# A change to a kernel

A Trainium2 kernel in Tile for eight cores. Each change is traced through the code before it is run; then its result is given, and at the end why.

## The inputs

From the reference program:

~~~python
D_MODEL = 1024
BATCH = 1
SEQ = 512
DEPTH = 2
N_A_LAYERS = DEPTH // 2
N_B_LAYERS = DEPTH - N_A_LAYERS
D_SSM = D_MODEL
SSM_GROUP = 16
N_GROUPS = D_SSM // SSM_GROUP
STATE = 64
N_HEADS = 16
HEAD_DIM = 64
D_ATT = N_HEADS * HEAD_DIM
D_FF = 2816
CONV_W = 3
Q_BLOCK = 128
EPS = 1e-6
DT_MIN = 1e-3
DT_MAX = 1e-1
kernel_name = "yoco_s5_stickbreaking_convffn"
_drawn_inputs = setup_float32
def setup_float32(seed: int = 0) -> dict:
    key = jax.random.key(0)
    ks = jax.random.split(key, 24)
    f32 = jnp.float32
    nrm = lambda k, shape, s: jax.random.normal(k, shape, f32) * s
    n_idx = jnp.arange(STATE, dtype=f32)
    return {
        "x": jax.random.normal(ks[0], (BATCH, SEQ, D_MODEL), f32),
        "norm_mix": 1.0 + nrm(ks[1], (DEPTH, D_MODEL), 0.02),
        "norm_ffn": 1.0 + nrm(ks[2], (DEPTH, D_MODEL), 0.02),
        "norm_kv": 1.0 + nrm(ks[3], (D_MODEL,), 0.02),
        "norm_final": 1.0 + nrm(ks[4], (D_MODEL,), 0.02),
        "ssm_w_in": nrm(ks[5], (N_A_LAYERS, D_MODEL, D_SSM), D_MODEL ** -0.5),
        "ssm_a_re": -0.5 * jnp.exp(nrm(ks[6], (N_A_LAYERS, N_GROUPS, STATE), 0.05)),
        "ssm_a_im": math.pi * n_idx + nrm(ks[7], (N_A_LAYERS, N_GROUPS, STATE), 0.01),
        "ssm_log_dt": jax.random.uniform(ks[8], (N_A_LAYERS, N_GROUPS), f32,
                                         minval=math.log(DT_MIN), maxval=math.log(DT_MAX)),
        "ssm_b_re": nrm(ks[9], (N_A_LAYERS, N_GROUPS, STATE, SSM_GROUP), (2 * SSM_GROUP) ** -0.5),
        "ssm_b_im": nrm(ks[10], (N_A_LAYERS, N_GROUPS, STATE, SSM_GROUP), (2 * SSM_GROUP) ** -0.5),
        "ssm_c_re": nrm(ks[11], (N_A_LAYERS, N_GROUPS, SSM_GROUP, STATE), (2 * STATE) ** -0.5),
        "ssm_c_im": nrm(ks[12], (N_A_LAYERS, N_GROUPS, SSM_GROUP, STATE), (2 * STATE) ** -0.5),
        "ssm_d": nrm(ks[13], (N_A_LAYERS, N_GROUPS, SSM_GROUP), 1.0),
        "ssm_w_glu": nrm(ks[14], (N_A_LAYERS, D_SSM, 2 * D_MODEL), D_SSM ** -0.5),
        "kv_w": nrm(ks[15], (D_MODEL, 2 * D_ATT), D_MODEL ** -0.5),
        "attn_w_q": nrm(ks[16], (N_B_LAYERS, D_MODEL, D_ATT), D_MODEL ** -0.5),
        "attn_w_o": nrm(ks[17], (N_B_LAYERS, D_ATT, D_MODEL), D_ATT ** -0.5),
        "ffn_w_up": nrm(ks[18], (DEPTH, D_MODEL, 2 * D_FF), D_MODEL ** -0.5),
        "ffn_conv_w": nrm(ks[19], (DEPTH, CONV_W, 1, D_FF), CONV_W ** -0.5),
        "ffn_conv_b": nrm(ks[20], (DEPTH, D_FF), 0.01),
        "ffn_w_down": nrm(ks[21], (DEPTH, D_FF, D_MODEL), D_FF ** -0.5),
    }
def setup_float32(seed=0):
    import zlib
    import numpy as np
    out = dict(_drawn_inputs(seed))
    spreads = {}
    factors = {'norm_mix': 5.397,
     'norm_ffn': 2.792,
     'norm_kv': 5.365,
     'norm_final': 2.871,
     'ssm_a_re': 8.0,
     'ssm_b_re': 3.203,
     'ssm_b_im': 3.168,
     'ssm_c_re': 3.215,
     'ssm_c_im': 3.161,
     'ffn_conv_b': 8.0}
    for name, (base, spread) in spreads.items():
        noise = np.random.default_rng([zlib.crc32(name.encode()), seed]).standard_normal(out[name].shape)
        drawn = base * np.exp(spread * noise) if base else spread * noise
        out[name] = __import__('jax').numpy.asarray(drawn.astype(out[name].dtype))
    for name, factor in factors.items():
        out[name] = (out[name] * factor).astype(out[name].dtype)
    return out
def setup_inputs():
    return {k: jnp.asarray(v).astype(jnp.bfloat16) for k, v in setup_float32(0).items()}
~~~

## The kernel

This version passes the check below.

~~~python
import math
from contextlib import ExitStack
import numpy as np
import concourse.bass as bass
from concourse import mybir
G8 = [list(range(8))]
ACT = mybir.ActivationFunctionType
ALU = mybir.AluOpType
BF = mybir.dt.bfloat16
F32 = mybir.dt.float32
HF = mybir.dt.float16
AX8 = ("core_a", "core_b", "hbm")
TWO_PI = 6.2831845
MAGIC = 12582912.0
def input_shard_spec():
    return {
        "ssm_w_in": (None, None, AX8),
        "ssm_a_re": (None, AX8, None),
        "ssm_a_im": (None, AX8, None),
        "ssm_log_dt": (None, AX8),
        "ssm_b_re": (None, AX8, None, None),
        "ssm_b_im": (None, AX8, None, None),
        "ssm_c_re": (None, AX8, None, None),
        "ssm_c_im": (None, AX8, None, None),
        "ssm_d": (None, AX8, None),
        "attn_w_q": (None, None, AX8),
        "ffn_conv_w": (None, None, None, AX8),
        "ffn_conv_b": (None, AX8),
        "ffn_w_down": (None, AX8, None),
    }
def _consts():
    p = np.arange(128)
    ident = np.eye(128)
    bmask = (p[:, None] // 16 == p[None, :] // 16).astype(np.float32)
    tri = -(p[:, None] >= p[None, :]).astype(np.float32)
    ones = -np.ones((128, 128), np.float32)
    cm = (p[:, None] < p[None, :]).astype(np.float32)
    bm = np.where(cm > 0, 0.0, -60000.0)
    perm = np.zeros((128, 128))
    perm[p[:64] + 64, p[:64]] = 1
    perm[p[:64], p[:64] + 64] = -1
    b16 = np.concatenate([ident, bmask, perm, tri, ones, cm, bm], 1)
    b16 = b16.astype(np.float16)
    sel32 = (p[:, None] % 32 == p[None, :] % 32).astype(np.float32)
    kv = np.tile(np.arange(9)[None, :], (128, 1))
    cv = np.tile((8 * np.arange(64))[None, :], (128, 1))
    sgn = np.where(p < 64, 1.0, -1.0)[:, None]
    even = ((p // 16) % 2 == 0).astype(np.float32)[:, None]
    hpi = np.full((128, 1), math.pi / 2)
    mhalf = np.full((128, 1), -0.5)
    f32 = np.concatenate([kv, cv, sgn, -sgn, even, 1 - even, hpi, mhalf, sel32], 1)
    return b16, f32.astype(np.float32)
def kernel(tc, ins, outs):
    nc = tc.nc
    out = outs[0]
    b16_np, f32_np = _consts()
    b16_d = nc.inline_tensor(b16_np, name="cst_b16")
    f32_d = nc.inline_tensor(f32_np, name="cst_f32")
    NF = f32_np.shape[1]
    pid = nc.sync.partition_id()
    with tc.sbuf_pool(name="sb", bufs=1) as sb:
        def T(shape, dt, name, tag=None, bufs=1):
            if tag is None:
                return sb.tile(shape, dt, name=name)
            return sb.tile(shape, dt, name=name, tag=tag, bufs=bufs)
        ET = mybir.EngineType
        cur = [None, None]
        stack = ExitStack()
        def scratch(name, engines=()):
            stack.close()
            if name:
                cur[0] = stack.enter_context(tc.sbuf_pool(name=name, bufs=1, reuse_waits="tile"))
                cur[1] = stack.enter_context(tc.psum_pool(name="p" + name, bufs=1, reuse_waits="tile"))
                stack.enter_context(tc.manual_schedule(engines=set(engines)))
        scratch("sc1", (ET.Pool, ET.SP, ET.PE, ET.DVE, ET.Activation))
        def S(shape, dt, name, tag=None, bufs=1):
            if tag is None:
                return cur[0].tile(shape, dt, name=name)
            return cur[0].tile(shape, dt, name=name, tag=tag, bufs=bufs)
        def PS(tag, shape=(128, 512), dt=F32, bufs=None):
            return cur[1].tile(list(shape), dt, name=tag, tag=tag, bufs=bufs or {"mm": 6, "acc": 2, "tr": 2, "b4": 1}[tag])
        V, A, P, TE, SY = nc.vector, nc.scalar, nc.gpsimd, nc.tensor, nc.sync
        cf = T([128, NF], F32, "cf")
        cb = T([128, 896], HF, "cb")
        x0 = T([64, 1024], BF, "x0")
        ldt = T([128, 8], BF, "ldt")
        rowsA, rowsN, rowsB = T([16, 128], BF, "rowsA"), T([16, 128], BF, "rowsN"), T([8, 128], BF, "rowsB")
        bst = T([128, 2, 8, 16], BF, "bst")
        cnat = T([128, 192], BF, "cnat")
        win = T([128, 8, 128], BF, "win")
        dcol = T([128, 1], BF, "dcol")
        crow = T([8, 352], BF, "crow")
        wglu = T([128, 8, 2048], BF, "wglu")
        xr = [T([128, 256], BF, f"xr{h}") for h in range(2)]
        wup = [T([128, 8, 2, 352], BF, f"wup{l}") for l in range(2)]
        wdn = [T([128, 3, 1024], BF, f"wdn{l}") for l in range(2)]
        wq = T([128, 8, 128], BF, "wq")
        wkv = T([128, 8, 2, 128], BF, "wkv")
        wo = T([128, 8, 1024], BF, "wo")
        gfin = T([128, 256], BF, "gfin")
        gnf = [T([128, 256], BF, f"gnf{l}") for l in range(2)]
        warm = T([128, 1], F32, "warm")
        V.memset(warm[:], 0.0)
        CA = [S([128, 9, 4, 48], HF, f"CA{i}") for i in range(2)]
        mm_ = [S([128, 8, 64], HF, f"m{i}") for i in range(2)]
        rho = S([128, 8, 64], F32, "rho")
        V.memset(rho[:, :, 0:1], 0.0)
        for i in range(2):
            V.memset(CA[i][:, :, :, 16:32], 0.0)
            V.memset(mm_[i][:, :, 0:1], 0.0)
        A.dma_start(out=rowsA[0:8, :], in_=ins["ssm_a_re"][0].unsqueeze(1).to_broadcast([8, 2, 64]))
        A.dma_start(out=rowsA[8:16, :], in_=ins["ssm_a_im"][0].unsqueeze(1).to_broadcast([8, 2, 64]))
        A.activation(warm[:], warm[:], ACT.Exp)
        P.dma_start(out=cb[:, 0:384], in_=b16_d[:, 0:384])
        P.dma_start(out=ldt[:], in_=ins["ssm_log_dt"][:, :].to_broadcast([128, 8]))
        for h in range(2):
            SY.dma_start(out=x0[32 * h:32 * h + 32, :], in_=ins["x"][0, bass.ds(pid * 32 + 256 * h, 32), :])
        P.dma_start(out=cf[:, 0:79], in_=f32_d[:, 0:79])
        P.dma_start(out=rowsN[:], in_=ins["norm_mix"].rearrange("l (k c) -> (l k) c", c=128))
        bre = ins["ssm_b_re"][0].rearrange("g p h -> p g h")
        bim = ins["ssm_b_im"][0].rearrange("g p h -> p g h")
        P.dma_start(out=cnat[:, 0:64], in_=ins["ssm_c_re"][0].rearrange("g h p -> (g h) p"))
        P.dma_start(out=cnat[:, 64:128], in_=ins["ssm_c_im"][0].rearrange("g h p -> (g h) p"))
        bld = [(bst[0:64, 0], bre), (bst[64:128, 0], bim), (bst[0:64, 1], bim), (bst[64:128, 1], bre)]
        wsrc = ins["ssm_w_in"][0].rearrange("(k p) c -> p k c", p=128)
        for k in range(0, 8, 4):
            SY.dma_start(out=win[:, k:k + 4, :], in_=wsrc[:, k:k + 4, :])
            SY.dma_start(out=bld[k // 2][0], in_=bld[k // 2][1])
            SY.dma_start(out=bld[k // 2 + 1][0], in_=bld[k // 2 + 1][1])
        def load_glu(k, c, n):
            return SY.dma_start(out=wglu[:, k, c:c + n], in_=ins["ssm_w_glu"][0, 128 * k:128 * k + 128, c:c + n])
        for i in range(3):
            load_glu(i // 2, 1024 * (i % 2), 1024)
        def after(d, gate):
            tc.add_manual_dep(d.ins, gate, mybir.DependencyInfo(mybir.DependencyClass.Sync, mybir.DependencyReason.DATA), reason="keeps the queue free for an exchange")
        def load_rest(gate):
            d = SY.dma_start(out=rowsB[0:8, :], in_=ins["norm_kv"].rearrange("(k c) -> k c", c=128))
            after(d, gate)
            SY.dma_start(out=crow[0:6, :], in_=ins["ffn_conv_w"].rearrange("l t o c -> (l t o) c"))
            SY.dma_start(out=crow[6:8, :], in_=ins["ffn_conv_b"][:, :])
            SY.dma_start(out=dcol[:], in_=ins["ssm_d"][0].rearrange("g h -> (g h)").unsqueeze(1))
            load_glu(1, 1024, 1024)
            for k in range(2, 8):
                load_glu(k, 0, 1024)
                load_glu(k, 1024, 1024)
            for h in range(2):
                for j in range(4):
                    SY.dma_start(out=xr[h][32 * j:32 * j + 32, :],
                                 in_=ins["x"][0, bass.ds(pid * 32 + 256 * h, 32), 256 * j:256 * j + 256])
            def load_row(dst, src, eng=SY):
                for j in range(4):
                    eng.dma_start(out=dst[32 * j:32 * j + 32, :], in_=src[256 * j:256 * j + 256].unsqueeze(0).to_broadcast([32, 256]))
            def load_up(l, v, gate=None):
                src = ins["ffn_w_up"][l].rearrange("(k p) c -> p k c", p=128)
                for k, n in ((0, 2), (2, 1), (3, 2), (5, 1), (6, 2)):
                    d = SY.dma_start(out=wup[l][:, k:k + n, v, :], in_=src[:, k:k + n, bass.ds(pid * 352 + 2816 * v, 352)])
                    if gate is not None:
                        after(d, gate)
                        gate = None
            def load_down(l, gate=None):
                for i in range(3):
                    n = 128 if i < 2 else 96
                    for c in range(0, 1024, 512):
                        d = SY.dma_start(out=wdn[l][0:n, i, c:c + 512], in_=ins["ffn_w_down"][l, 128 * i:128 * i + n, c:c + 512])
                        if gate is not None:
                            after(d, gate)
                            gate = None
            load_up(0, 0)
            load_up(0, 1)
            load_down(0)
            kvs = ins["kv_w"].rearrange("(k p) c -> p k c", p=128)
            qsrc = ins["attn_w_q"][0].rearrange("(k p) c -> p k c", p=128)
            for k in range(0, 8, 2):
                SY.dma_start(out=wq[:, k:k + 2, :], in_=qsrc[:, k:k + 2, :])
                SY.dma_start(out=wkv[:, k:k + 2, 0, :], in_=kvs[:, k:k + 2, bass.ds(pid * 128, 128)])
                SY.dma_start(out=wkv[:, k:k + 2, 1, :], in_=kvs[:, k:k + 2, bass.ds(pid * 128 + 1024, 128)])
            SY.dma_start(out=cb[:, 384:896], in_=b16_d[:, 384:896])
            for k in range(8):
                for c in range(0, 1024, 512):
                    SY.dma_start(out=wo[:, k, c:c + 512], in_=ins["attn_w_o"][0, 128 * k:128 * k + 128, c:c + 512])
            return load_row, load_up, load_down
        ident, bmask, perm, tri, mones, cmask, bneg = (cb[:, 128 * i:128 * i + 128] for i in range(7))
        kvec, cvec, sel32 = cf[:, 0:9], cf[:, 9:73], cf[:, 79:207]
        sgn, nsgn, mev, mod_, hpi, mhalf = (cf[:, 73 + i:74 + i] for i in range(6))
        def allgather(src, name, n, tag=None, dt=HF, stream=None):
            dst = S([128, 8, n], dt, name, tag, 3)
            with tc.collective(replica_groups=G8, shared_outs=[dst[:]], sems=1, stream=stream) as cc:
                inc = cc.remote_dma_broadcast_einops(dst[:], src, remote_sem=cc.sems[0], repeat="R p f -> S p R f")
                cc.wait_inc(cc.sems[0], inc, acquire=[dst[:]])
            return dst
        def alltoall(src, shape, pattern, name, sizes=None, tag=None, stream=None):
            dst = S(shape, HF, name, tag, 2)
            with tc.collective(replica_groups=G8, shared_outs=[dst[:]], sems=1, stream=stream) as cc:
                inc = cc.remote_dma_broadcast_einops(dst[:], src, remote_sem=cc.sems[0], rearrange=pattern, sizes=sizes)
                cc.wait_inc(cc.sems[0], inc, acquire=[dst[:]])
            return dst
        R, RN = T([128, 16], F32, "R"), T([128, 16], F32, "RN")
        pt = PS("tr")
        TE.matmul(pt[:, 0:16], rowsA[:, :], ident[0:16, 0:16], start=True, stop=True)
        V.tensor_copy(R[:], pt[:, 0:16])
        are, aim = R[:, 0:8], R[:, 8:16]
        g_nm0, g_nm1 = RN[:, 0:8], RN[:, 8:16]
        R2 = T([128, 8], F32, "R2")
        g_kv = R2[:, 0:8]
        cwt = T([128, 3, 8], F32, "cwt")
        def late_rows():
            pt = PS("tr")
            TE.matmul(pt[:, 0:8], rowsB[:, :], ident[0:8, 0:8], start=True, stop=True)
            V.tensor_copy(R2[:], pt[:, 0:8])
            pt = PS("tr")
            for i in range(3):
                n = 128 if i < 2 else 96
                TE.matmul(pt[0:n, 8 * i:8 * i + 8], crow[:, 128 * i:128 * i + n], ident[0:8, 0:8], start=True, stop=True, skip_group_check=True)
            V.tensor_copy(cwt[:, 0:2, :], pt[:, 0:16].rearrange("p (a b) -> p a b", a=2))
            V.tensor_copy(cwt[0:96, 2, :], pt[0:96, 16:24])
        def heat(n, tag="tr"):
            wt = PS(tag)
            for _ in range(n):
                TE.matmul(wt[:, 0:384], ident, cb[:, 0:384], start=True, stop=True)
        sq, f_, am, p1, p2 = (S([128, 2, 8], F32, n) for n in ("sq", "f", "am", "p1", "p2"))
        den = S([128, 8], F32, "den")
        araim = R[:, 0:16].rearrange("p (v g) -> p v g", v=2)
        V.tensor_tensor(sq[:], araim, araim, ALU.mult)
        V.tensor_tensor(den[:], sq[:, 0], sq[:, 1], ALU.add)
        V.reciprocal(den[:], den[:])
        heat(4)
        dt_ = S([128, 8], F32, "dt_")
        A.activation(dt_[:], ldt[:], ACT.Exp)
        ar, th = S([128, 8], F32, "ar"), S([128, 8], F32, "th")
        V.scalar_tensor_tensor(th[:], aim, 1.0 / (2 * math.pi), dt_[:], op0=ALU.mult, op1=ALU.mult)
        V.tensor_tensor(ar[:], are, dt_[:], ALU.mult)
        shk, shc = [128, 9, 8], [128, 8, 64]
        angk, rdk, mag = (S(shk, F32, n) for n in ("angk", "rdk", "mag"))
        angc, rdc = S(shc, F32, "angc"), S(shc, F32, "rdc")
        kb = kvec.unsqueeze(2).to_broadcast(shk)
        ss0, jk0 = S([64, 4], F32, "ss0"), S([64, 1024], F32, "jk0")
        A.activation(jk0[:, 0:512], x0[:, 0:512], ACT.Square, accum_out=ss0[:, 0:1])
        V.tensor_tensor_reduce(jk0[:, 512:1024], x0[:, 512:1024], x0[:, 512:1024], 1.0, 1024e-6, ALU.mult, ALU.add, ss0[:, 1:2])
        V.tensor_scalar(ss0[:, 2:3], ss0[:, 0:1], ss0[:, 1:2], 1.0 / 1024, op0=ALU.add, op1=ALU.mult)
        P.tensor_tensor(ss0[:, 3:4], ss0[:, 2:3], mhalf[0:64], ALU.pow)
        rs0 = ss0[:, 3:4]
        V.tensor_tensor(mag[:], ar[:].unsqueeze(1).to_broadcast(shk), kb, ALU.mult)
        A.activation(mag[:], mag[:], ACT.Exp)
        V.tensor_tensor(angk[:], th[:].unsqueeze(1).to_broadcast(shk), kb, ALU.mult)
        V.tensor_scalar(rdk[:], angk[:], MAGIC, MAGIC, op0=ALU.add, op1=ALU.subtract)
        V.tensor_tensor(angk[:], angk[:], rdk[:], ALU.subtract)
        prn = PS("acc")
        TE.matmul(prn[:, 0:16], rowsN[:, :], ident[0:16, 0:16], start=True, stop=True)
        V.tensor_copy(RN[:], prn[:, 0:16])
        heat(3)
        def cos_sin(ang, shape, name):
            cs = S([shape[0], 2] + shape[1:], F32, "cs" + name)
            ab = S(shape, F32, "ab" + name)
            A.activation(cs[:, 1], ang[:], ACT.Sin, scale=TWO_PI)
            A.activation(ab[:], ang[:], ACT.Abs)
            A.activation(cs[:, 0], ab[:], ACT.Sin, scale=-TWO_PI, bias=hpi)
            return cs
        csk = cos_sin(angk, shk, "k")
        h0 = T([64, 1024], HF, "h0")
        V.tensor_scalar(h0[:], x0[:], rs0, None, op0=ALU.mult)
        pt = PS("tr", (128, 1024), HF)
        for b in range(8):
            TE.transpose(pt[:, 64 * b:64 * b + 64], h0[:, 128 * b:128 * b + 128], ident[0:64, 0:64])
        V.tensor_tensor(angc[:], th[:].unsqueeze(2).to_broadcast(shc), cvec.unsqueeze(1).to_broadcast(shc), ALU.mult)
        V.tensor_copy(cnat[:, 128:192], cnat[:, 0:64])
        ptc = PS("tr")
        for v in range(2):
            TE.matmul(ptc[:, 128 * v:128 * v + 128], cnat[:, 64 * v:64 * v + 128], ident, start=True, stop=True, skip_group_check=True)
        h0T = [T([128, 8, 32], HF, f"h0T{h}") for h in range(2)]
        h0g = [S([128, 8, 256], HF, f"h0g{h}") for h in range(2)]
        for h in range(2):
            gate = V.tensor_tensor(h0T[h][:], pt[:, 0:512].rearrange("p (b h t) -> p h b t", b=8, h=2)[:, h],
                                   g_nm0.unsqueeze(2).to_broadcast([128, 8, 32]), ALU.mult)
        with tc.collective(replica_groups=G8, shared_outs=[h0g[0][:], h0g[1][:]], sems=2) as cc:
            incs = [cc.remote_dma_broadcast_einops(h0g[h][:], h0T[h][:].rearrange("p k t -> p (k t)"), remote_sem=cc.sems[h],
                                                   repeat="R p f -> S p R f") for h in range(2)]
            for h in range(2):
                cc.wait_inc(cc.sems[h], incs[h], acquire=[h0g[h][:]])
        load_row, load_up, load_down = load_rest(gate.ins.name)
        V.tensor_scalar(rdc[:], angc[:], MAGIC, MAGIC, op0=ALU.add, op1=ALU.subtract)
        ARI, ARh, ARx = S([128, 2, 9, 8], F32, "ARI"), S([128, 2, 9, 8], HF, "ARh"), S([128, 2, 8, 8, 16], HF, "ARx")
        V.tensor_tensor(ARI[:], csk[:], mag[:].unsqueeze(1).to_broadcast([128, 2, 9, 8]), ALU.mult)
        V.tensor_copy(ARh[:], ARI[:])
        XYc = S([128, 2, 8, 16], HF, "XYc")
        A.copy(ARx[:, 0], ARI[:, 0, 0:8, :].unsqueeze(3).to_broadcast([128, 8, 8, 16]))
        A.activation(XYc[:, 0].rearrange("p g h -> p (g h)"), ptc[:, 0:128], ACT.Copy, scale=sgn)
        A.mul(XYc[:, 1].rearrange("p g h -> p (g h)"), ptc[:, 128:256], -1.0)
        A.copy(ARx[:, 1], ARI[:, 1, 0:8, :].unsqueeze(3).to_broadcast([128, 8, 8, 16]))
        P.tensor_tensor(angc[:], angc[:], rdc[:], ALU.subtract)
        V.tensor_scalar(bst[:, 1], bst[:, 1], nsgn, None, op0=ALU.mult)
        V.tensor_scalar(am[:, 0], ARI[:, 0, 1, :], 1.0, None, op0=ALU.subtract)
        V.tensor_copy(am[:, 1], ARI[:, 1, 1, :])
        V.tensor_tensor(p1[:], am[:], are.unsqueeze(1).to_broadcast([128, 2, 8]), ALU.mult)
        V.tensor_tensor(p2[:], am[:], aim.unsqueeze(1).to_broadcast([128, 2, 8]), ALU.mult)
        V.tensor_tensor(f_[:, 0], p1[:, 0], p2[:, 1], ALU.add)
        V.tensor_tensor(f_[:, 1], p1[:, 1], p2[:, 0], ALU.subtract)
        V.tensor_tensor(f_[:], f_[:], den[:].unsqueeze(1).to_broadcast([128, 2, 8]), ALU.mult)
        m1, m2 = (S([128, 2, 8, 16], F32, f"bm{i}") for i in range(2))
        XY = S([128, 2, 8, 16], HF, "XY")
        for mt, v in ((m1, 0), (m2, 1)):
            V.tensor_tensor(mt[:], bst[:], f_[:, v, :].unsqueeze(1).unsqueeze(3).to_broadcast([128, 2, 8, 16]), ALU.mult)
        V.tensor_tensor(XY[:, 0], m1[:, 0], m2[:, 1], ALU.add)
        V.tensor_tensor(XY[:, 1], m1[:, 1], m2[:, 0], ALU.subtract)
        def ks(a, k):
            return a.unsqueeze(1).to_broadcast([128, k, 8, 16])
        def kg(v, k):
            return ARh[:, v, 0:k, :].unsqueeze(3).to_broadcast([128, k, 8, 16])
        c1, c2 = S([128, 9, 8, 16], HF, "c1"), S([128, 9, 8, 16], HF, "c2")
        P.tensor_tensor(c1[:], ks(XYc[:, 0], 9), kg(0, 9), ALU.mult)
        P.tensor_tensor(c2[:], ks(XYc[:, 1], 9), kg(1, 9), ALU.mult)
        P.tensor_copy(rho[:, :, 1:64], mag[:, 8, :].unsqueeze(2).to_broadcast([128, 8, 63]))
        csc = cos_sin(angc, shc, "c")
        cosT, sinT = csc[:, 0], csc[:, 1]
        q1, q2, AB = (S([128, 8, 8, 16], HF, n) for n in ("q1", "q2", "AB"))
        V.tensor_tensor(q1[:], ks(XY[:, 0], 8), ARx[:, 0], ALU.mult)
        V.tensor_tensor(q2[:], ks(XY[:, 1], 8), ARx[:, 1], ALU.mult)
        V.tensor_tensor(AB[:], q1[:], q2[:], ALU.add)
        heat(6)
        us, use = S([128, 8, 64], HF, "us"), S([128, 8, 2, 64], HF, "use")
        upp = [None, None]
        def umm(h):
            upp[h] = PS("acc")
            h0v = h0g[h][:].rearrange("p r (k t) -> p k r t", k=8)
            for k in range(8):
                TE.matmul(upp[h][:, 0:256].rearrange("p (r t) -> p r t", r=8), win[:, k, :], h0v[:, k], start=(k == 0), stop=(k == 7), skip_group_check=True)
        def uview(h):
            return upp[h][:, 0:256].rearrange("p (c r) -> p r c", r=8)
        W = S([128, 8, 192], HF, "W")
        umm(0)
        umm(1)
        A.activation(use[:, :, 0, 0:32], uview(0), ACT.Copy, scale=mev)
        V.tensor_scalar(use[:, :, 1, 0:32], uview(0), mod_, None, op0=ALU.mult)
        ptw = [PS("tr", (128, 4, 128), HF) for _ in range(2)]
        for k in range(8):
            TE.transpose(ptw[k // 4][:, k % 4, :], AB[:, k].rearrange("p g h -> p (g h)"), ident)
        A.activation(use[:, :, 0, 32:64], uview(1), ACT.Copy, scale=mev)
        V.tensor_scalar(use[:, :, 1, 32:64], uview(1), mod_, None, op0=ALU.mult)
        A.copy(W[:, 0:4, 0:128], ptw[0][:])
        V.tensor_copy(W[:, 4:8, 0:128], ptw[1][:])
        V.tensor_scalar(W[:, :, 128:192], W[:, :, 0:64], -1.0, None, op0=ALU.mult)
        pB = PS("b4", (128, 4, 512))
        for v in range(2):
            for r in range(8):
                for gp in range(4):
                    o = pB[:, gp, 0:256].rearrange("p (v e c) -> p v e c", v=2, e=2)[:, v]
                    TE.matmul(o, W[32 * gp:32 * gp + 32, 7 - r, 64 * v:64 * v + 128], use[32 * gp:32 * gp + 32, r],
                              start=(r == 0), stop=(r == 7), skip_group_check=True)
        for h in range(2):
            A.copy(us[:, :, 32 * h:32 * h + 32], uview(h))
        for e in range(2):
            V.tensor_tensor(CA[0][:, :, :, 32 * e:32 * e + 16],
                            c1[:].rearrange("p k (a e) h -> p k a e h", e=2)[:, :, :, e, :],
                            c2[:].rearrange("p k (a e) h -> p k a e h", e=2)[:, :, :, e, :], ALU.add)
        Kr, Kj = S([128, 8, 128], HF, "Kr"), S([128, 9, 128], HF, "Kj")
        dcf = S([128, 1], F32, "dcf")
        V.tensor_copy(dcf[:], dcol[:])
        V.tensor_scalar(Kj[:, 8, :], ident, dcf[:], None, op0=ALU.mult)
        for half in range(2):
            pk = PS("tr", (128, 4, 4, 2, 16))
            for e in range(2):
                TE.matmul(pk[:, :, :, e, :], XY[:, 0].rearrange("p g h -> p (g h)"), CA[0][:, 4 * half:4 * half + 4, :, 32 * e:32 * e + 16],
                          start=(e == 0), stop=True, skip_group_check=True)
            A.copy(Kr[:, half * 4:half * 4 + 4, :], pk[:].rearrange("p j a e h -> p j (a e h)"))
            P.tensor_tensor(Kj[:, 4 * half:4 * half + 4, :], Kr[:, 4 * half:4 * half + 4, :], bmask.unsqueeze(1).to_broadcast([128, 4, 128]), ALU.mult)
        P.dma_start(out=cf[:, 79:207], in_=f32_d[:, 79:207])
        load_row(gnf[0], ins["norm_ffn"][0], P)
        for kk in range(0, 9, 3):
            px = PS("tr", (128, 3, 4, 2, 16))
            for e in range(2):
                TE.matmul(px[:, :, :, e, :], perm, CA[0][:, kk:kk + 3, :, 32 * e:32 * e + 16], start=(e == 0), stop=True, skip_group_check=True)
            o = CA[1][:, kk:kk + 3, :, :]
            for e in range(2):
                A.copy(o[:, :, :, 32 * e:32 * e + 16], px[:, :, :, e, :])
        gl = T([128, 1], F32, "gl")
        A.activation(gl[:], warm[:], ACT.Gelu_apprx_tanh)
        Bt, Bu, St = (S([128, 8, 64], F32, n) for n in ("Bt", "Bu", "St"))
        pv = pB[:, :, 0:256].rearrange("p g (v e c) -> p v g e c", e=2, v=2)
        for t, v, tb in ((Bt, 0, cosT), (Bu, 1, sinT)):
            V.tensor_tensor(t[:].rearrange("p (g e) c -> p g e c", e=2), pv[:, v], tb.rearrange("p (g e) c -> p g e c", e=2), ALU.mult)
        V.tensor_tensor(Bt[:], Bt[:], Bu[:], ALU.add)
        V.tensor_tensor_scan(St[:].rearrange("p g c -> p (g c)"), rho[:].rearrange("p g c -> p (g c)"),
                             Bt[:].rearrange("p g c -> p (g c)"), 0.0, ALU.mult, ALU.add)
        for i, tb in enumerate((cosT, sinT)):
            V.tensor_tensor(mm_[i][:, :, 1:64], tb[:, :, 0:63], St[:, :, 0:63], ALU.mult)
        heat(2)
        yp = PS("acc")
        ypv = yp[:].rearrange("p (r c) -> p r c", r=8)
        TE.matmul(ypv[:], Kj[:, 8, :], us[:], start=True, stop=False, skip_group_check=True)
        for j in range(8):
            TE.matmul(ypv[:, j:8, :], Kj[:, j, :], us[:, 0:8 - j, :], start=False, stop=False, skip_group_check=True)
        for i in range(2):
            for r in range(8):
                for e in range(2):
                    for gp in range(4):
                        TE.matmul(ypv[32 * gp:32 * gp + 32, r, :], CA[i][:, r + 1, gp, 16 * e:16 * e + 32],
                                  mm_[i][:, 2 * gp + e, :], start=False, stop=(i == 1 and e == 1), skip_group_check=True)
        ysb = T([128, 8, 2, 4, 8], HF, "ysb")
        for h in range(2):
            A.activation(ysb[:, :, h], yp[:].rearrange("p (r h s c) -> p h s c r", r=8, h=2, s=8)[:, h], ACT.Gelu_apprx_tanh)
        yg = T([128, 8, 64], HF, "yg")
        with tc.collective(replica_groups=G8, shared_outs=[yg[:]], sems=1, stream=1) as cc:
            inc = cc.remote_dma_broadcast_einops(yg[:], ysb[:].rearrange("p s h c r -> p s (h c r)"), remote_sem=cc.sems[0], rearrange="R p S f -> S p R f")
            cc.wait_inc(cc.sems[0], inc, acquire=[yg[:]])
        scratch("sc2", (ET.Pool, ET.SP, ET.PE, ET.DVE, ET.Activation))
        xs = [None, None]
        wqs, wks, wvs = (T([128, 8, 128], HF, n) for n in ("wqs", "wks", "wvs"))
        def fold():
            P.tensor_tensor(wqs[:], wq[:], g_nm1.unsqueeze(2).to_broadcast([128, 8, 128]), ALU.mult)
            P.tensor_tensor(wks[:], wkv[:, :, 0, :], g_kv.unsqueeze(2).to_broadcast([128, 8, 128]), ALU.mult)
            P.tensor_tensor(wvs[:], wkv[:, :, 1, :], g_kv.unsqueeze(2).to_broadcast([128, 8, 128]), ALU.mult)
        def rowpack(lhs, w, base, pz, c0):
            for k in range(8):
                for j in range(4):
                    TE.matmul(pz[32 * j:32 * j + 32, c0:c0 + 256], lhs(k), w[:, k, base + 256 * j:base + 256 * j + 256],
                              start=(k == 0), stop=(k == 7), skip_group_check=True)
        gz, sqs, hbs, hv, rss = {}, {}, {}, {}, {}
        def glu(h):
            gz[h] = PS("mm")
            for k in range(8):
                for j in range(4):
                    TE.matmul(gz[h][32 * j:32 * j + 32, :].rearrange("p (v c) -> p v c", v=2), yg[:, k, 32 * h:32 * h + 32],
                              wglu[:, k, :].rearrange("p (v c) -> p v c", v=2)[:, :, 256 * j:256 * j + 256], start=(k == 0), stop=(k == 7), skip_group_check=True)
        def glu2(h):
            z = gz[h]
            sg = T([128, 256], F32, f"sg{h}")
            A.activation(sg[:], z[:, 256:512], ACT.Tanh, scale=0.5)
            V.scalar_tensor_tensor(sg[:], sg[:], 1.0, z[:, 0:256], op0=ALU.add, op1=ALU.mult)
            x1 = T([128, 256], F32, f"x1{h}")
            V.scalar_tensor_tensor(x1[:], sg[:], 0.5, xr[h][:], op0=ALU.mult, op1=ALU.add)
            xs[h] = x1
        def nsq(h, name):
            junk = S([128, 256], HF, "junk" + name, "junk", 2)
            ss = T([128, 1], F32, "ss" + name)
            A.activation(junk[:], xs[h][:], ACT.Square, accum_out=ss[:])
            sqs[h] = ss
        def nsqv(h, name):
            junk = S([128, 256], F32, "jv" + name, "jv", 1)
            sqs[h] = ss = T([128, 1], F32, "ss" + name)
            V.tensor_tensor_reduce(junk[:], xs[h][:], xs[h][:], 1.0, 0.0, ALU.mult, ALU.add, ss[:])
        xts = {}
        def ncast(h, name, gain=None):
            xh = T([128, 256], HF, "xh" + name)
            if gain is None:
                V.tensor_copy(xh[:], xs[h][:])
            else:
                V.tensor_tensor(xh[:], xs[h][:], gain[:], ALU.mult)
            hbs[h] = xh
        def ntr(h):
            pt = PS("tr", (128, 1024), HF)
            for b in range(2):
                TE.transpose(pt[:, 128 * b:128 * b + 128], hbs[h][:, 128 * b:128 * b + 128], ident)
            xts[h] = T([128, 256], HF, f"xt{h}", f"xt{h}", 2)
            A.copy(xts[h][:], pt[:, 0:256])
        def nsel(h, name, n=32):
            pt = PS("tr")
            TE.matmul(pt[:, 0:1], sel32, sqs[h][:], start=True, stop=True)
            nt = T([128, 2], F32, "nt" + name)
            V.tensor_scalar(nt[:, 0:1], pt[:, 0:1], 1.0 / 1024, 1e-6, op0=ALU.mult, op1=ALU.add)
            P.tensor_tensor(nt[:, 1:2], nt[:, 0:1], mhalf, ALU.pow)
            rss[h] = nt[:, 1:2]
        def ngo(h, name, send=None):
            pr = PS("tr")
            TE.matmul(pr[:, 0:32], rss[h][0:32].to_broadcast([32, 128]), sel32[0:32, 0:32], start=True, stop=True)
            hT = T([128, 8, 32], HF, "hT" + name)
            V.tensor_tensor(hT[:].rearrange("p (j b) t -> p j b t", j=4), xts[h][:].rearrange("p (b j t) -> p j b t", b=2, j=4),
                            pr[:, 0:32].unsqueeze(1).unsqueeze(1).to_broadcast([128, 4, 2, 32]), ALU.mult)
            if send is None:
                g = allgather(hT[:].rearrange("p k t -> p (k t)"), "g" + name, 256, "gx", stream=h)
            else:
                g = send(hT[:].rearrange("p k t -> p (k t)"))
            hv[h] = g[:].rearrange("p r (k t) -> p r k t", k=8)
        gprev = [None] * 3
        acts, parts, rvs, sms = {}, {}, {}, {}
        gus, acs, gss, gates = {}, {}, {}, {}
        def table(func):
            A.activation(gl[:], warm[:], func)
        def upmm(l, h, i, v):
            n = 128 if i < 2 else 96
            gus[l, h, i, v] = PS("mm")
            for k in range(8):
                TE.matmul(gus[l, h, i, v][0:n, 0:256].rearrange("p (r t) -> p r t", r=8),
                          wup[l][:, k, v, 128 * i:128 * i + n], hv[h][:, :, k, :],
                          start=(k == 0), stop=(k == 7), skip_group_check=True)
        def upg(l, h, i):
            n = 128 if i < 2 else 96
            upmm(l, h, i, 0)
            gs = S([128, 258], F32, f"gs{l}{h}{i}", "gs", 6)
            if h == 0:
                V.memset(gs[0:n, 0:2], 0.0)
            else:
                V.tensor_copy(gs[0:n, 0:2], gss[l, 0, i][0:n, 256:258])
            A.copy(gs[0:n, 2:258], gus[l, h, i, 0][0:n, 0:256])
            gss[l, h, i] = gs
        def upc1(l, h, i):
            n = 128 if i < 2 else 96
            acs[l, h, i] = ac = S([128, 256], F32, f"ac{l}{h}{i}", "ac", 4)
            V.tensor_scalar(ac[0:n], gss[l, h, i][0:n, 2:258], cwt[0:n, i, 3 * l + 2:3 * l + 3], cwt[0:n, i, 6 + l:7 + l], op0=ALU.mult, op1=ALU.add)
        def upv2(l, h, i):
            n = 128 if i < 2 else 96
            gs, ac = gss[l, h, i], acs[l, h, i]
            for tap in (1, 0):
                V.scalar_tensor_tensor(ac[0:n], gs[0:n, tap:tap + 256], cwt[0:n, i, 3 * l + tap:3 * l + tap + 1], ac[0:n], op0=ALU.mult, op1=ALU.add)
        def ups(l, h, i):
            n = 128 if i < 2 else 96
            A.activation(acs[l, h, i][0:n], acs[l, h, i][0:n], ACT.Silu)
        def upc2(l, h, i):
            upv2(l, h, i)
            ups(l, h, i)
        def upc(l, h, i):
            upc1(l, h, i)
            upc2(l, h, i)
        def upm(l, h, i):
            n = 128 if i < 2 else 96
            at = S([128, 256], HF, f"at{l}{h}{i}", "at", 6)
            gates[l, h, i] = V.tensor_tensor(at[0:n].rearrange("p (a s t) -> p s a t", a=2, s=8),
                            acs[l, h, i][0:n].rearrange("p (s a t) -> p s a t", s=8, a=2),
                            gus[l, h, i, 1][0:n, 0:256].rearrange("p (s a t) -> p s a t", s=8, a=2), ALU.mult)
            acts[l, h, i] = at
        def up(l, h, i):
            upg(l, h, i)
            upmm(l, h, i, 1)
            upc(l, h, i)
            upm(l, h, i)
        def down(l, h, c, own=None):
            if own is not None:
                part = own[:].rearrange("p (j a) c -> p j a c", a=2)
            else:
                if c == 0:
                    parts[l, h] = S([128, 4, 2, 256], HF, f"part{l}{h}", "part", 2)
                part = parts[l, h][:, 2 * c:2 * c + 2]
            for a in range(2):
                pd = PS("mm")
                for i in range(3):
                    n = 128 if i < 2 else 96
                    TE.matmul(pd[:], acts[l, h, i][0:n, 128 * a:128 * a + 128],
                              wdn[l][0:n, i, 512 * c:512 * c + 512], start=(i == 0), stop=(i == 2))
                eng = V.tensor_copy if a else A.copy
                eng(part[:, :, a, :], pd[:].rearrange("p (j c) -> p j c", j=2))
        def send(l, h):
            rvs[l, h] = alltoall(parts[l, h][:].rearrange("p j a c -> p (j a c)"), [128, 8, 256], "R (S t) (q c) -> S (q t) R c",
                                 f"rv{l}{h}", sizes={"q": 8, "t": 16}, tag="rv", stream=h)
        def summ(l, h, q0=0, q1=128):
            if q0 == 0:
                sms[h] = PS("mm")
            sm = sms[h]
            for r in range(8):
                TE.matmul(sm[q0:q1, 0:256], ident[q0:q1, q0:q1], rvs[l, h][q0:q1, r, :], start=(r == 0), stop=(r == 7), skip_group_check=True)
            if q1 < 128:
                return
            if (l, h) != (1, 0):
                xsum(l, h)
        def xsum(l, h):
            sm = sms[h]
            xn = T([128, 256], F32, f"xf{l}{h}")
            gates[l, h] = V.tensor_tensor(xn[:], sm[:, 0:256], xs[h][:], ALU.add)
            xs[h] = xn
        kT = T([128, 512], HF, "kT")
        vv = T([128, 4, 128], HF, "vv")
        qTs, zs, Ls, vTs, ops, obs = {}, {}, {}, {}, {}, {}
        def proj(h, w, pz, c0):
            for k in range(8):
                TE.matmul(pz[:, c0:c0 + 256].rearrange("p (r t) -> p r t", r=8), w[:, k, :], hv[h][:, :, k, :],
                          start=(k == 0), stop=(k == 7), skip_group_check=True)
        def qproj(h):
            qp = PS("mm")
            proj(h, wqs, qp, 0)
            qTs[h] = T([128, 256], HF, f"qT{h}")
            A.mul(qTs[h][:], qp[:, 0:256], 0.125)
        def kproj(h):
            kp = PS("mm")
            proj(h, wks, kp, 0)
            V.tensor_copy(kT[:, 256 * h:256 * h + 256], kp[:, 0:256])
        def vproj(h):
            vp = PS("mm")
            proj(h, wvs, vp, 0)
            vTs[h] = T([128, 256], HF, f"vT{h}")
            A.copy(vTs[h][:], vp[:, 0:256])
        def vtr(h):
            pt = PS("tr", (128, 1024), HF)
            for a in range(2):
                TE.transpose(pt[:, 128 * a:128 * a + 128], vTs[h][:, 128 * a:128 * a + 128], ident)
            V.tensor_copy(vv[:, 2 * h:2 * h + 2, :], pt[:, 0:256].rearrange("p (a c) -> p a c", a=2))
        def diag2(ap):
            return ap.rearrange("p (b c) -> p b c", c=128)[:, 0::2, :]
        def score(h, n, q):
            z = PS("mm")
            zs[h, n, q] = z
            dg = q == h
            wd = 384 if dg else 512
            s0 = 256 * q
            kk = kT[64 * n:64 * n + 64, :]
            qq = qTs[h][64 * n:64 * n + 64, :]
            TE.matmul(z[:, 0:256], kk[:, s0:s0 + 128], qq, start=True, stop=True, skip_group_check=True)
            TE.matmul(z[:, 256:wd], kk[:, s0 + 128:s0 + 256], qq[:, 128:256] if dg else qq, start=False, stop=True, skip_group_check=True)
            nm = f"{h}{n}{q}"
            L = S([128, 512], HF, "L" + nm, "L", 6)
            A.activation(L[:, 0:wd], z[:, 0:wd], ACT.Softplus)
            Ls[h, n, q] = L
        def maskL(h, n):
            L = Ls[h, n, h]
            if True:
                V.scalar_tensor_tensor(diag2(L[:, 0:384]), diag2(L[:, 0:384]), 60000.0, cmask.unsqueeze(1).to_broadcast([128, 2, 128]), op0=ALU.min, op1=ALU.mult)
        def weigh(h, n, q):
            z, L = zs[h, n, q], Ls[h, n, q]
            dg = q == h
            wd = 384 if dg else 512
            def acc(o, w, r):
                TE.matmul(o, w, r, start=False, stop=True, skip_group_check=True)
            if dg:
                acc(diag2(z[:, 0:384]), ident, bneg.unsqueeze(1).to_broadcast([128, 2, 128]))
            acc(z[:, 0:wd], tri, L[:, 0:wd])
            if dg:
                acc(z[:, 128:256], mones, L[:, 256:384])
            else:
                acc(z[:, 0:256], mones, L[:, 256:512])
                L1 = Ls[h, n, 1]
                acc(z[:].rearrange("p (e t) -> p e t", e=2), mones, L1[:, 0:256].unsqueeze(1).to_broadcast([128, 2, 256]))
                acc(z[:].rearrange("p (e t) -> p e t", e=2)[:, :, 128:256], mones, L1[:, 256:384].unsqueeze(1).to_broadcast([128, 2, 128]))
            w = S([128, 512], HF, f"w{h}{n}{q}", "w", 4)
            A.activation(w[:, 0:wd], z[:, 0:wd], ACT.Exp)
            return w
        def apply(h, n, q, w, first, last):
            if (h, 0) not in ops:
                ops[h, 0] = PS("tr")
            o = ops[h, 0][64 * n:64 * n + 64, :]
            vn = vv[:, :, 64 * n:64 * n + 64]
            TE.matmul(o[:, 0:256], vn[:, 2 * q, :], w[:, 0:256], start=first, stop=False, skip_group_check=True)
            if q == h:
                TE.matmul(o[:, 128:256], vn[:, 2 * q + 1, :], w[:, 256:384], start=False, stop=last, skip_group_check=True)
            else:
                TE.matmul(o[:, 0:256], vn[:, 2 * q + 1, :], w[:, 256:512], start=False, stop=last, skip_group_check=True)
        def osend(h):
            ob = T([128, 8, 32], HF, f"ob{h}")
            V.tensor_copy(ob[:], ops[h, 0][:, 0:256].rearrange("p (s t) -> p s t", s=8))
            obs[h] = alltoall(ob[:], [128, 8, 32], "R p S f -> S p R f", f"og{h}", stream=h)
        def oproj(h):
            wp = PS("mm")
            rowpack(lambda k: obs[h][:, k, :], wo, 0, wp, 0)
            x3 = T([128, 256], F32, f"x3{h}")
            gates["x3", h] = V.tensor_tensor(x3[:], wp[:, 0:256], xs[h][:], ALU.add)
            xs[h] = x3
        fin = {}
        def fsend(h):
            fy = S([128, 256], HF, f"fy{h}")
            gates["fy", h] = V.tensor_tensor(fy[:], xs[h][:], gfin[:], ALU.mult)
            gy, gr = S([128, 8, 256], HF, f"fg{h}", "gx", 3), S([128, 8], F32, f"fr{h}")
            with tc.collective(replica_groups=G8, shared_outs=[gy[:], gr[:]], sems=2, stream=h) as cc:
                i0 = cc.remote_dma_broadcast_einops(gy[:], fy[:], remote_sem=cc.sems[0], repeat="R p f -> S p R f")
                nsel(h, f"d{h}", 1)
                i1 = cc.remote_dma_broadcast_einops(gr[:].unsqueeze(2), rss[h], remote_sem=cc.sems[1], repeat="R p f -> S p R f")
                cc.wait_inc(cc.sems[0], i0, acquire=[gy[:]])
                cc.wait_inc(cc.sems[1], i1, acquire=[gr[:]])
            fin[h] = gy, gr
        def finish(h):
            gy, gr = fin[h]
            fo = S([128, 8, 256], BF, f"fo{h}")
            for r in range(8):
                if r < 5:
                    V.tensor_scalar(fo[:, r], gy[:, r], gr[:, r:r + 1], None, op0=ALU.mult)
                else:
                    A.mul(fo[:, r], gy[:, r], gr[:, r:r + 1])
            for j in range(4):
                (A if h and j % 2 else SY).dma_start(
                    out=out[0, 256 * h:256 * h + 256, 256 * j:256 * j + 256].rearrange("(r t) c -> t r c", r=8),
                    in_=fo[32 * j:32 * j + 32, :, :])
        late_rows()
        heat(6)
        glu(0)
        glu(1)
        glu2(0)
        nsq(0, "a0")
        ncast(0, "a0", gnf[0])
        ntr(0)
        nsel(0, "a0")
        heat(3)
        ngo(0, "a0")
        heat(5)
        glu2(1)
        nsq(1, "a1")
        table(ACT.Silu)
        ncast(1, "a1", gnf[0])
        ntr(1)
        nsel(1, "a1")
        heat(3)
        ngo(1, "a1")
        fold()
        upg(0, 0, 0)
        upmm(0, 0, 0, 1)
        upc(0, 0, 0)
        upm(0, 0, 0)
        for i in range(1, 3):
            up(0, 0, i)
        up(0, 1, 0)
        down(0, 0, 0)
        down(0, 0, 1)
        send(0, 0)
        up(0, 1, 1)
        upg(0, 1, 2)
        summ(0, 0)
        load_up(1, 0, gates[0, 0].ins.name)
        load_row(gnf[1], ins["norm_ffn"][1])
        nsq(0, "b0")
        ncast(0, "b0", None)
        upc1(0, 1, 2)
        upmm(0, 1, 2, 1)
        ntr(0)
        nsel(0, "b0")
        upc2(0, 1, 2)
        table(ACT.Softplus)
        heat(3)
        ngo(0, "b0")
        upm(0, 1, 2)
        heat(3)
        down(0, 1, 0)
        down(0, 1, 1)
        send(0, 1)
        qproj(0)
        kproj(0)
        vproj(0)
        score(0, 0, 0)
        score(0, 1, 0)
        maskL(0, 0)
        maskL(0, 1)
        table(ACT.Exp)
        summ(0, 1)
        nsqv(1, "b1")
        ncast(1, "b1", None)
        vtr(0)
        nsel(1, "b1")
        ntr(1)
        w0 = weigh(0, 0, 0)
        w1 = weigh(0, 1, 0)
        table(ACT.Softplus)
        apply(0, 0, 0, w0, True, True)
        apply(0, 1, 0, w1, True, True)
        obs[0], gb1 = T([128, 8, 32], HF, "og0"), S([128, 8, 256], HF, "gb1", "gx", 3)
        with tc.collective(replica_groups=G8, shared_outs=[obs[0][:], gb1[:]], sems=2, stream=0) as cc:
            ob = T([128, 8, 32], HF, "ob0")
            V.tensor_copy(ob[:], ops[0, 0][:, 0:256].rearrange("p (s t) -> p s t", s=8))
            i0 = cc.remote_dma_broadcast_einops(obs[0][:], ob[:], remote_sem=cc.sems[0], rearrange="R p S f -> S p R f")
            i1 = []
            def bsend(src):
                i1.append(cc.remote_dma_broadcast_einops(gb1[:], src, remote_sem=cc.sems[1], repeat="R p f -> S p R f"))
                return gb1
            ngo(1, "b1", bsend)
            cc.wait_inc(cc.sems[0], i0, acquire=[obs[0][:]])
            cc.wait_inc(cc.sems[1], i1[0], acquire=[gb1[:]])
        heat(4)
        oproj(0)
        load_up(1, 1, gates["x3", 0].ins.name)
        nsq(0, "c0")
        ncast(0, "c0", gnf[1])
        qproj(1)
        ntr(0)
        nsel(0, "c0")
        kproj(1)
        ngo(0, "c0")
        vproj(1)
        score(1, 0, 1)
        score(1, 1, 1)
        score(1, 0, 0)
        score(1, 1, 0)
        table(ACT.Exp)
        maskL(1, 0)
        maskL(1, 1)
        vtr(1)
        w = {}
        w[0, 1] = weigh(1, 0, 1)
        w[1, 1] = weigh(1, 1, 1)
        upg(1, 0, 0)
        w[0, 0] = weigh(1, 0, 0)
        w[1, 0] = weigh(1, 1, 0)
        upc1(1, 0, 0)
        upv2(1, 0, 0)
        table(ACT.Silu)
        upmm(1, 0, 0, 1)
        for n in range(2):
            apply(1, n, 1, w[n, 1], True, False)
            apply(1, n, 0, w[n, 0], False, True)
        osend(1)
        ups(1, 0, 0)
        upm(1, 0, 0)
        upg(1, 0, 1)
        upc1(1, 0, 1)
        upv2(1, 0, 1)
        oproj(1)
        nsq(1, "c1")
        ncast(1, "c1", gnf[1])
        ups(1, 0, 1)
        upmm(1, 0, 1, 1)
        upg(1, 0, 2)
        ntr(1)
        nsel(1, "c1")
        upm(1, 0, 1)
        upc1(1, 0, 2)
        upmm(1, 0, 2, 1)
        ngo(1, "c1")
        upc2(1, 0, 2)
        upm(1, 0, 2)
        load_down(1, gates["x3", 1].ins.name)
        load_row(gfin, ins["norm_final"])
        down(1, 0, 0)
        down(1, 0, 1)
        send(1, 0)
        up(1, 1, 0)
        upg(1, 1, 1)
        upc(1, 1, 1)
        summ(1, 0)
        xsum(1, 0)
        nsq(0, "d0")
        upmm(1, 1, 1, 1)
        upm(1, 1, 1)
        fsend(0)
        upg(1, 1, 2)
        upc(1, 1, 2)
        upmm(1, 1, 2, 1)
        heat(2)
        upm(1, 1, 2)
        dst = S([128, 8, 256], HF, "rv11", "rv", 2)
        rvs[1, 1] = dst
        pt2 = [S([128, 4, 256], HF, f"pt2{c}") for c in range(2)]
        with tc.collective(replica_groups=G8, shared_outs=[dst[:]], sems=2, stream=1) as cc:
            for c in range(2):
                down(1, 1, c, pt2[c])
                inc = cc.remote_dma_broadcast_einops(dst[64 * c:64 * c + 64], pt2[c][:].rearrange("p j c -> p (j c)"), remote_sem=cc.sems[c],
                                                     rearrange="R (S t) (q c) -> S (q t) R c", sizes={"q": 4, "t": 16})
            for c in range(2):
                cc.wait_inc(cc.sems[c], inc, acquire=[dst[64 * c:64 * c + 64]])
        finish(0)
        heat(8)
        summ(1, 1, 0, 64)
        summ(1, 1, 64, 128)
        nsq(1, "d1")
        fsend(1)
        finish(1)
        scratch(None)
~~~

## The check

Each version is built for the chip and then run in the instruction-level simulator with its race detector on. The run must end, and the outputs must be finite and agree with the reference within bounds. A version can fail by a data race, a semaphore race, a deadlock, NaN or inf, wrong values, a read of memory that it has not written, or a refusal by the build. The simulator fills memory that was never written with NaN and refuses most reads of bytes that still belong to an earlier tile. Tile gives a tile its slot at its first write; tiles of one tag take their slots in the order in which the code first writes them, while other ready work may be reordered; a deadlock over slots is found when the kernel is built. The race detector takes semaphore waits and drains, with what follows from them, as order. Queue order serves between TensorE's matmuls and transposes, except in the row-tile case below; on another engine it does not order a compute instruction's write after an earlier compute instruction's read, whatever the distance. It also counts as data races, when nothing orders them, two engines on one PSUM bank and 32-partition quadrant, reads included; two matmuls from different row tiles of one tiling mode into one bank and quadrant; and two Pool instructions in which different Q7 cores both read or both write the same 16 partitions, the cores being counted from each operand's start partition. A wait on an engine's compute instruction covers its earlier compute instructions. Most reads of SBUF or PSUM bytes last written under another tensor's name are refused, padding included.

## Change 1, to the kernel above

~~~diff
--- before.py
+++ after.py
@@ -481,9 +481,8 @@
                 TE.matmul(gus[l, h, i, v][0:n, 0:256].rearrange("p (r t) -> p r t", r=8),
                           wup[l][:, k, v, 128 * i:128 * i + n], hv[h][:, :, k, :],
                           start=(k == 0), stop=(k == 7), skip_group_check=True)
-        def upg(l, h, i):
+        def upe(l, h, i):
             n = 128 if i < 2 else 96
-            upmm(l, h, i, 0)
             gs = S([128, 258], F32, f"gs{l}{h}{i}", "gs", 6)
             if h == 0:
                 V.memset(gs[0:n, 0:2], 0.0)
@@ -491,6 +490,9 @@
                 V.tensor_copy(gs[0:n, 0:2], gss[l, 0, i][0:n, 256:258])
             A.copy(gs[0:n, 2:258], gus[l, h, i, 0][0:n, 0:256])
             gss[l, h, i] = gs
+        def upg(l, h, i):
+            upmm(l, h, i, 0)
+            upe(l, h, i)
         def upc1(l, h, i):
             n = 128 if i < 2 else 96
             acs[l, h, i] = ac = S([128, 256], F32, f"ac{l}{h}{i}", "ac", 4)
@@ -521,7 +523,18 @@
             upmm(l, h, i, 1)
             upc(l, h, i)
             upm(l, h, i)
-        def down(l, h, c, own=None):
+        pds = {}
+        def dmm(l, h, c, a, i):
+            n = 128 if i < 2 else 96
+            TE.matmul(pds[l, h, c, a][:], acts[l, h, i][0:n, 128 * a:128 * a + 128],
+                      wdn[l][0:n, i, 512 * c:512 * c + 512], start=(i == 0), stop=(i == 2), skip_group_check=True)
+        def down1(l, h):
+            for c in range(2):
+                for a in range(2):
+                    pds[l, h, c, a] = PS("mm")
+                    for i in range(2):
+                        dmm(l, h, c, a, i)
+        def down2(l, h, c, own=None):
             if own is not None:
                 part = own[:].rearrange("p (j a) c -> p j a c", a=2)
             else:
@@ -529,13 +542,9 @@
                     parts[l, h] = S([128, 4, 2, 256], HF, f"part{l}{h}", "part", 2)
                 part = parts[l, h][:, 2 * c:2 * c + 2]
             for a in range(2):
-                pd = PS("mm")
-                for i in range(3):
-                    n = 128 if i < 2 else 96
-                    TE.matmul(pd[:], acts[l, h, i][0:n, 128 * a:128 * a + 128],
-                              wdn[l][0:n, i, 512 * c:512 * c + 512], start=(i == 0), stop=(i == 2))
+                dmm(l, h, c, a, 2)
                 eng = V.tensor_copy if a else A.copy
-                eng(part[:, :, a, :], pd[:].rearrange("p (j c) -> p j c", j=2))
+                eng(part[:, :, a, :], pds[l, h, c, a][:].rearrange("p (j c) -> p j c", j=2))
         def send(l, h):
             rvs[l, h] = alltoall(parts[l, h][:].rearrange("p j a c -> p (j a c)"), [128, 8, 256], "R (S t) (q c) -> S (q t) R c",
                                  f"rv{l}{h}", sizes={"q": 8, "t": 16}, tag="rv", stream=h)
@@ -690,10 +699,11 @@
         upm(0, 0, 0)
         for i in range(1, 3):
             up(0, 0, i)
+        down1(0, 0)
+        down2(0, 0, 0)
+        down2(0, 0, 1)
+        send(0, 0)
         up(0, 1, 0)
-        down(0, 0, 0)
-        down(0, 0, 1)
-        send(0, 0)
         up(0, 1, 1)
         upg(0, 1, 2)
         summ(0, 0)
@@ -707,12 +717,11 @@
         nsel(0, "b0")
         upc2(0, 1, 2)
         table(ACT.Softplus)
-        heat(3)
+        down1(0, 1)
         ngo(0, "b0")
         upm(0, 1, 2)
-        heat(3)
-        down(0, 1, 0)
-        down(0, 1, 1)
+        down2(0, 1, 0)
+        down2(0, 1, 1)
         send(0, 1)
         qproj(0)
         kproj(0)
@@ -767,9 +776,10 @@
         w = {}
         w[0, 1] = weigh(1, 0, 1)
         w[1, 1] = weigh(1, 1, 1)
-        upg(1, 0, 0)
+        upmm(1, 0, 0, 0)
         w[0, 0] = weigh(1, 0, 0)
         w[1, 0] = weigh(1, 1, 0)
+        upe(1, 0, 0)
         upc1(1, 0, 0)
         upv2(1, 0, 0)
         table(ACT.Silu)
@@ -786,21 +796,22 @@
         oproj(1)
         nsq(1, "c1")
         ncast(1, "c1", gnf[1])
+        load_down(1, gates["x3", 1].ins.name)
+        load_row(gfin, ins["norm_final"])
         ups(1, 0, 1)
         upmm(1, 0, 1, 1)
-        upg(1, 0, 2)
         ntr(1)
         nsel(1, "c1")
         upm(1, 0, 1)
+        upg(1, 0, 2)
         upc1(1, 0, 2)
         upmm(1, 0, 2, 1)
         ngo(1, "c1")
         upc2(1, 0, 2)
         upm(1, 0, 2)
-        load_down(1, gates["x3", 1].ins.name)
-        load_row(gfin, ins["norm_final"])
-        down(1, 0, 0)
-        down(1, 0, 1)
+        down1(1, 0)
+        down2(1, 0, 0)
+        down2(1, 0, 1)
         send(1, 0)
         up(1, 1, 0)
         upg(1, 1, 1)
@@ -814,14 +825,14 @@
         upg(1, 1, 2)
         upc(1, 1, 2)
         upmm(1, 1, 2, 1)
-        heat(2)
         upm(1, 1, 2)
+        down1(1, 1)
         dst = S([128, 8, 256], HF, "rv11", "rv", 2)
         rvs[1, 1] = dst
         pt2 = [S([128, 4, 256], HF, f"pt2{c}") for c in range(2)]
         with tc.collective(replica_groups=G8, shared_outs=[dst[:]], sems=2, stream=1) as cc:
             for c in range(2):
-                down(1, 1, c, pt2[c])
+                down2(1, 1, c, pt2[c])
                 inc = cc.remote_dma_broadcast_einops(dst[64 * c:64 * c + 64], pt2[c][:].rearrange("p j c -> p (j c)"), remote_sem=cc.sems[c],
                                                      rearrange="R (S t) (q c) -> S (q t) R c", sizes={"q": 4, "t": 16})
             for c in range(2):
~~~

### Trace

1. The hunks in order.
 - `upg` splits into `upmm(l, h, i, 0)` plus `upe` (tag "gs", 6 slots).
 - `down` splits into `dmm`, `down1` (four "mm" PSUM tiles, i = 0 and 1) and `down2` (i = 2, then the copies); the dict `pds` is new.
 - Layer 0, half 0: down and `send(0, 0)` move ahead of `up(0, 1, 0)`.
 - Layer 0, half 1: `down1(0, 1)` goes before `ngo(0, "b0")`; two `heat(3)` leave (tag "tr").
 - `upe(1, 0, 0)` moves behind two `weigh` calls.
 - `load_down(1)` and the `gfin` load move up; `upg(1, 0, 2)` moves behind `upm(1, 0, 1)`.
 - `down1(1, 0)` is called before its `down2` calls; `heat(2)` leaves; `down1(1, 1)` stands before the `rv11` collective.

2. Names and shapes. All eight old `down(` calls are replaced, and `pds` has its keys (l, h, c, a) filled by `down1` before `down2` reads them. Each pd is [128, 512] fp32, which is 2 KiB, one bank. For i = 2, n = 96, and both operands are sliced `[0:n]`, as in the old loop. Operands remain SBUF into PSUM, and the copies run on V and A. No SBUF tile is added.

3. Can four open accumulation groups disturb each other? The Trainium skill's PSUM page says `first_mm` clears bits over the bank containing the output, and that two open groups conflict only in the same bank and quadrant. The four pds tiles are live together, so they hold four different banks. Each gets start at i = 0, then i = 1, then i = 2 with start false. Between them run only matmuls into other tiles: the `pr` matmul of `ngo` goes to a "tr" bank. The sums survive.

4. Does `down1(0, 0)` find slots without waiting on a later PE instruction? The "mm" order is gz0, gz1, 000v0, 000v1, 001v0, 001v1, 002v0, 002v1, pd1 to pd4. With six slots, 002v0 and 002v1 can take the slots of gz0 and gz1, and pd1 to pd4 can take those of 000v0, 000v1, 001v0, 001v1. These are released by `A.copy` in `upe` and by `upm(0, 0, 0)`, `upm(0, 0, 1)`, all written earlier. `acts` for i = 0 and 1 are written by those same `upm`s, and i = 2 by `upm(0, 0, 2)`, also earlier. It closes.

5. `send(0, 0)` ahead of `up(0, 1, 0)`: part and rv are first users of their tags, and the payload is complete after `down2(0, 0, 1)`. `up(0, 1, 0)` needs hv[1], gathered in `ngo(1, "a1")`, which still precedes. It needs 2 slots at first: 002v0 and 002v1, freed by the A copy and `upm(0, 0, 2)`. The following tiles take the pd slots, which the `down2` copies free, again earlier in the code.

6. `down1(0, 1)` while gus(0, 1, 2, 1) is still unread: is that a cycle? Order: 010v0, 010v1, 011v0, 011v1, 012v0, sm, 012v1, pd1 to pd4. 012v1 can reuse 010v0; pd1 to pd4 can reuse 010v1, 011v0, 011v1 and 012v0. Their readers are `upm(0, 1, 0)`, the A copy and `upm(0, 1, 1)`, then the A copy of 012; all stand earlier. Live banks total 5 of 6. After it, PE runs `pr`, V makes hT, then V runs `upm(0, 1, 2)`, and only then does PE need acts(0, 1, 2) in `down2`. V waits on `pr`, which waits on no later V work. `qproj(0)` takes the slot of sm, read by `xsum(0, 0)`; `kproj(0)` takes 012v1, freed by `upm(0, 1, 2)`. No cycle.

7. Do the removed `heat` calls carry a wait? They write scratch "tr" tiles that nothing reads. The "tr" sequence becomes ntr, nsel, pr: pr takes the ntr slot, freed by `A.copy` into xts, earlier in the code. Likewise for `heat(2)` before `upm(1, 1, 2)`. No data passes through them.

8. `upe(1, 0, 0)` after the weighs. "mm" order: q, k, v, z101, z111, z100, z110, 100v0, 100v1. z110 takes q's slot and 100v0 takes k's, both drained by copies written earlier; 100v1 takes v's. The four z banks are apart from 100v0, so the `start` of 100v0 does not clear bits that `weigh` accumulates on. A runs Exp, Exp, then the copy, and each Exp waits only on PE matmuls already ahead. `upc1(1, 0, 0)` still follows the gs write, and gss is set before it. gs100 reuses gs000, whose last readers are `upv2(0, 0, 0)` and the `upe(0, 1, 0)` boundary copy, long before.

9. The moved loads. `gates["x3", 1]` is set in `oproj(1)`, which precedes `load_down(1, ...)`. Could SP be held on that gate while something the gate needs sits behind it? The gate needs `obs[1]` from `osend(1)` and PE's rowpack, all written earlier; nothing behind the loads feeds it. wdn[1] and gfin are separate pool tiles without earlier readers, and wdn[1] is first read by `down1(1, 0)`, gfin by `fsend(0)`, both later; Tile supplies those waits.

10. `upg(1, 0, 2)` moved. PE: 101v1, ntr, nsel, 102v0, 102v1, `ngo`. V: `nsel` arithmetic, `upm(1, 0, 1)`, memset, `upc1(1, 0, 2)`. `upm(1, 0, 1)` needs Silu from `ups(1, 0, 1)` and 101v1, both earlier. "mm": 100v0, 100v1, 101v0, wp, 101v1, 102v0, 102v1, pd1 to pd4. pd1 can reuse 100v1, then 101v0, wp, 101v1: freed by `upm(1, 0, 0)`, the A copy, x3, `upm(1, 0, 1)`. Closed. at100 to at102 reuse at000 to at002, whose dmm reads end in `down2(0, 0, 1)`.

11. The `rv11` collective. Before `down1(1, 1)`: 110v0, 110v1, 111v0, sm, 111v1, 112v0, 112v1, so pd1 to pd4 can take 110v1, 111v0, sm, 111v1, freed by `upm(1, 1, 0)`, an A copy, `xsum(1, 0)`, `upm(1, 1, 1)`. Within the block, `down2` at c = 0 finishes pds (1,1,0,0) and (1,1,0,1) into pt2[0], then sends; c = 1 does the same. Shapes: `(j a)` of 4 gives j = 2, a = 2, and each copy is [128, 2, 256] on both sides. The collective's increments and waits are untouched. at110 to at112 reuse at010 to at012, released by `down2(0, 1, 1)`.

12. Same-bank access between engines: the copies in `down2` read a pd only after its i = 2 matmul, a dependency Tile sees on that tile, and no other tile shares the bank. The i = 2 matmul of 96 rows into a bank written with 128 rows starts at partition 0 in both cases, so the row position is one.

13. Weighing: the riskiest access is `down1(0, 1)` holding four banks with 012v1 still unread. It closes on the slot count of 5 of 6 and on `pr` preceding `upm(0, 1, 2)`. No fault was found in any place, so the forecast is a pass, with residual doubt about slot handling inside collective blocks.

Verdict before the run: it passes the check (chance of passing: 90 in 100).

### Result

The version passed the check.

## Why change 1 passed

A near version read memory that it had not written, or went out of bounds:

~~~text
concourse.bass_interp.WorkerFailure: Worker process crashed during simulation: 1 (exit code 1), 2 (exit code 1), 3 (exit code 1), 4 (exit code 1), 5 (exit code 1), 6 (exit code 1), 7 (exit code 1), 8 (exit code 1)
Worker 1 raised RuntimeError: Attempt to read data for sbuf tensor wdn1_125 (id: 24) accessed memory that's uninitialized
(The other workers' errors are in this exception's `raised`, and on stderr.)
~~~

From that version to this one:

~~~diff
--- before.py
+++ after.py
@@ -797,4 +797,6 @@
         nsq(1, "c1")
         ncast(1, "c1", gnf[1])
+        load_down(1, gates["x3", 1].ins.name)
+        load_row(gfin, ins["norm_final"])
         ups(1, 0, 1)
         upmm(1, 0, 1, 1)
@@ -809,6 +811,4 @@
         upm(1, 0, 2)
         down1(1, 0)
-        load_down(1, gates["x3", 1].ins.name)
-        load_row(gfin, ins["norm_final"])
         down2(1, 0, 0)
         down2(1, 0, 1)
~~~

The place that could most easily break is the first read of `wdn[1]`. The old `down` did all three matmuls in one call, after `load_down(1, ...)`. The split brings two of them forward: `down1(1, 0)` issues `dmm` for i = 0 and 1, which reads `wdn[l][0:n, i, 512 * c:512 * c + 512]`. In this version `load_down(1, gates["x3", 1].ins.name)` stands right after `ncast(1, "c1", gnf[1])`, ahead of `down1(1, 0)`. Tile therefore sees the DMA writes first and makes the matmuls wait for them. Its gate, x3 of half 1, is set earlier in `oproj(1)` and needs nothing behind the loads.

The near version differs only in the place of the two load lines: they stood between `down1(1, 0)` and `down2(1, 0, 0)`. There the i = 0 and 1 matmuls were traced before any write to `wdn[1]`, so no dependency on the load could hold them. Only i = 2, in `down2`, followed it. The message names that tensor: `sbuf tensor wdn1_125` "accessed memory that's uninitialized".

The rule that a read depends only on writes placed before it in the code comes from how Tile traces; the message confirms its result here.

The open PSUM groups hold because the four `pds` tiles take four banks.

On a chip. No chip run of this version is shown, and a pass in the simulator leaves that open.

The trace in hindsight. Step 9 decided it: "wdn[1] is first read by `down1(1, 0)`", with the loads placed before that call. A recount gives the same "mm" orders in steps 4, 6, 8, 10 and 11 with six slots, and 5 live banks in step 6. Step 13 named `down1(0, 1)` as the riskiest access, while the near run failed at the load order that step 9 had closed. The pass settles, for the simulator, the doubt left in step 13 about slot handling inside collective blocks. No step rested on left-out lines.

To carry over. When a function is split so that part of its matmuls run earlier, check for each weight tile that its load is written in the code before the first matmul that now reads it, not only before the later part.
